# A change to a kernel

A Trainium2 kernel in raw Bass. Each change is traced through the code before it is run; then its result is given, and at the end why.

## The inputs

From the reference program:

~~~python
D_MODEL = 1024
BATCH = 1
SEQ = 256
DEPTH = 1
GRID_W = 64
CTX_LEN = 256
RET_HEADS = 8
RET_QK_DIM = 64
RET_V_DIM = 128
RET_QK_WIDTH = RET_HEADS * RET_QK_DIM
RET_V_WIDTH = RET_HEADS * RET_V_DIM
CHUNK = 128
ROPE_BASE = 10000.0
FOURIER_GROUPS = 4
FOURIER_GROUP_DIM = 128
FOURIER_WIDTH = FOURIER_GROUPS * FOURIER_GROUP_DIM
Q_OFF = 0
K_OFF = Q_OFF + RET_QK_WIDTH
V_OFF = K_OFF + RET_QK_WIDTH
G_OFF = V_OFF + RET_V_WIDTH
F_OFF = G_OFF + RET_V_WIDTH
IN_COLS = F_OFF + FOURIER_WIDTH
N_BRANCHES = 2
FFN_DIM = 2816
CONV_W = 3
N_MOD = 6
EPS = 1e-6
CHUNK_2 = 64
RMS_EPS = 1e-6
RW_HEADS = 8
RW_HEAD_DIM = 64
RW_WIDTH = RW_HEADS * RW_HEAD_DIM
RW_DECAY_LORA = 64
RW_AAA_LORA = 64
RW_GATE_LORA = 128
RW_GN_EPS = 64e-5
ML_HEADS = 4
ML_HEAD_DIM = 128
ML_WIDTH = ML_HEADS * ML_HEAD_DIM
ML_CONV = 4
ML_NORM_EPS = 1e-5
N_BRANCH = 2
PEER_HEADS = 8
PEER_KEYS = 128
PEER_EXPERTS = PEER_KEYS * PEER_KEYS
PEER_QDIM = 256
PEER_HALF = PEER_QDIM // 2
PEER_TOPK = 16
def setup_inputs(seed=0):
    out = dict(first_inputs(seed))
    for name, value in second_inputs(seed + 1).items():
        if name != "x":
            out[name + "_2"] = value
    return out
def setup_inputs(seed=0):
    import zlib
    import numpy as np
    out = dict(_drawn_inputs(seed))
    spreads = {}
    factors = {'b_mod': 2.731,
     'b_branch_gate': 36.556,
     'conv_b': 6.423,
     'norm1_g_2': 2.767,
     'rw_a0_2': 3.164,
     'rw_k_k_2': 64.0,
     'rw_k_a_2': 4.749,
     'rw_gn_w_2': 41.584,
     'rw_gn_b_2': 41.92,
     'ml_conv_q_b_2': 59.304,
     'ml_conv_k_b_2': 63.312,
     'ml_b_i_2': 64.0,
     'ml_norm_w_2': 39.84,
     'gate_b_2': 7.488,
     'norm2_g_2': 25.536,
     'final_g_2': 7.718}
    for name, (base, spread) in spreads.items():
        noise = np.random.default_rng([zlib.crc32(name.encode()), seed]).standard_normal(out[name].shape)
        drawn = base * np.exp(spread * noise) if base else spread * noise
        out[name] = __import__('jax').numpy.asarray(drawn.astype(out[name].dtype))
    for name, factor in factors.items():
        out[name] = (out[name] * factor).astype(out[name].dtype)
    return out
~~~

## The kernel

This version passes the check below. Parts that the changes do not touch are left out, as marked.

~~~python
from contextlib import ExitStack
import numpy as np
import concourse.bass as bass
from concourse import mybir
P = 128
D = 1024
KD = D // P
L = 256
RING = 3
LOOP = 6
F32 = mybir.dt.float32
F32R = mybir.dt.float32r
# ... lines 13 to 20 left out
PAGE = {}
NPAGES = 0
for _name, _n in PAGES:
    PAGE[_name] = NPAGES
    NPAGES += _n
MOD2 = 16
# ... lines 27 to 30 left out
TURN = {}
_t = 0
for _name, _n in TURNS:
    TURN[_name] = _t
    _t += _n
COLS = [("b_mod", 48), ("norm1_w", 8), ("b_bg", 16), ("norm2_w", 8), ("conv", 176), ("final_norm_w", 8),
        ("norm1_g_2", 8), ("mu", 14), ("w0", 4), ("a0", 4), ("k_k", 4), ("k_a", 4), ("r_k", 4), ("gn_w", 4),
        ("gn_b", 4), ("cqk", 40), ("ml_norm", 4), ("gate_b", 16), ("norm2_g", 8), ("dec_pair", 8), ("dec_row", 16),
        ("if_b", 2), ("eps6", 1), ("eps_gn", 1), ("eps_ml", 1)]
# ... lines 40 to 49 left out
    at, out = 0, {}
    for name, n in table:
        out[name] = (at, n)
        at += n
    return out, at
C1, N1 = widths(CONST1)
# ... lines 56 to 64 stand in the diff
 gram_mm x_init l_mm x_sb p1_sb x_mm xa_mm lv_sb u0_mm xa_sb s_sb sa_mm sa_sb ds_mm u0_sb y_mm y_sb y_ready
 xs_root x_in_psum subk_in key_sb key_mm selt_ready selt_mm oh_ready row_hot g_sb a_ready experts_done ach hn_cs
 hn_ln hn_root c_in cols_in lg_ready root1 hraw h_hi wctx_arg wctx w_q part_hi decay_arg conv_mid conv_u
 mqk_conv lf_abs lf_ln mqk_taps m_arg m_exp zs_ready kk_root scan_done w_exp g_arg g_exp row_square fg_in fin_sq
 fin_root dch part_in up_chain xfin a_chain mod2_in0 mod2_in1""".split()
def build(nc, t, out):
    with ExitStack() as ctx:
        S = {n: ctx.enter_context(nc.semaphore(n)) for n in dict.fromkeys(SEMS)}
        loaded = [ctx.enter_context(nc.semaphore(f"page_loaded{i}")) for i in range(RING)]
        acc_free = [S["acc_free0"], S["acc_free1"]]
        B0 = 16512
        def place(name, off, shape, dt=F32):
            return nc.alloc_sbuf_tensor_at(name, [P, *shape], dt, offset=B0 + 4 * off)
# ... lines 78 to 89 left out
        ps = ctx.enter_context(nc.psum_tensor("ps", [P, 8, 512], F32))
        def at(off, n, base=arena, **kw):
            v = base[:, off:off + n]
            return v.rearrange(kw.pop("r"), **kw) if kw else v
        def col(name, i=0, n=1):
            return cols[:, COL[name][0] + i:COL[name][0] + i + n]
# ... lines 96 to 105 left out
        def w3(off, a, b=L):
# ... lines 107 to 121 left out
        gates = w3(8704, 16)
# ... lines 123 to 129 left out
        oT = w3(25088, 8)
# ... lines 131 to 133 left out
        st_f = at(31232, 512)
        st_b = at(31744, 512)
# ... lines 136 to 139 left out
        zT = w3(16896, 4)
        mg = w3(14848, 8)
        sq_o = w3(29184, 8)
        sq = w3(8704, 8)
        uav = w3(27136, 4)
# ... lines 145 to 151 stand in the diff
        zd = w3(7168, 14)
        mqk_raw = w3(10752, 8, 259)
        mqk = w3(12832, 8)
        mv_tok = w3(14880, 2, 512)
        so = w3(15904, 4)
# ... lines 157 to 218 left out
        mod = small[:, 0:96].rearrange("p (m c) -> p m c", c=2)
        csil = small[:, 96:112].rearrange("p (k c) -> p k c", c=2)
# ... lines 221 to 224 left out
        gain2 = small[:, 184:192]
# ... lines 226 to 233 left out
        eps6, eps_gn, eps_ml = col("eps6"), col("eps_gn"), col("eps_ml")
        block = ctx.enter_context(nc.Block())
        @block.sync
        def _(sp):
# ... lines 238 to 241 left out
            sp.dma_start(xres[:], t["xT"][:, 0]).then_inc(S["x_in"], 16)
            sp.dma_start(xctx, t["xT"][:, 1]).then_inc(S["x_in"], 16)
            page(2)
            for p in range(RING, SPLIT0 + RING):
                sp.wait_ge(S["mod_used"], p - RING + 1)
                page(p)
            rounds = (NPAGES - SPLIT0) // RING - 1
            with sp.Fori(0, rounds) as i:
                for u in range(RING):
                    sp.wait_ge(S["lo_ready"], 2 * RING * i + (2 * u + 2))
                    page(SPLIT0 + RING + u, i)
            for p in range(SPLIT0 + RING + RING * rounds, NPAGES):
                sp.wait_ge(S["lo_ready"], 2 * (p - SPLIT0 - RING) + 2)
                page(p)
            for tt in range(2):
                sp.wait_ge(S["fin_out"], tt + 1)
                sp.dma_start(out[tt * P:(tt + 1) * P, :], fin[:, tt * 1024:(tt + 1) * 1024]).then_inc(S["out_dma"], 16)
            sp.wait_ge(S["out_dma"], 32)
        @block.gpsimd
        def _(pool):
            g = nc.gpsimd
# ... lines 263 to 292 stand in the diff
                g.tensor_tensor(decay[:, hh % 2], decay[:, hh % 2], c1("mask12"), ALU.mult).then_inc(S["decay_m"], 1)
            g.engine_nop().then_inc(S["ffn_ready"], 2)
            def gated_page(u, i=0):
                T, b = TURN["up"] + u, u % 2
                n = LOOP * i + u
                v = uav[:, 2 * b + 1, :]
                pool.wait_ge(S["gelu_done"], n + 1)
                pool.wait_ge(acc_free[T % 2], T // 2 + 1 + LOOP // 2 * i)
                g.tensor_tensor(v, ga[:, b, :], v, ALU.mult).then_inc(S["gated"], 1)
                pool.wait_ge(S["gated_hi"], n + 1)
                hi, lo = (ffn_r[q][:, bass.ds(n, 1), :].rearrange("p a n -> p (a n)") for q in range(2))
                g.tensor_tensor(lo, v, hi.bitcast(F32), ALU.subtract).then_inc(S["ffn_ready"], 1)
# ... lines 305 to 309 left out
            pool.wait_ge(S["x_new"], 2)
            g.memset(mqk_raw[:, :, 0:3], 0.0).then_inc(S["mqk_pad"], 1)
            pool.wait_ge(S["const2_in"], 16)
            pool.wait_ge(S["gram_sb"], 16)
            for lev in range(5):
                m = c2("levels")[:, lev * P:(lev + 1) * P].unsqueeze(1).to_broadcast([P, 4, P])
                for gr in range(4):
                    if lev:
                        pool.wait_ge(S["p1_mm"], 4 * (lev - 1) + gr + 1)
                    g.tensor_tensor(mt[:, 4 * gr:4 * gr + 4, :], gram[:, 4 * gr:4 * gr + 4, 0, :], m,
                                    ALU.mult).then_inc(S["mt_ready"], 1)
            def number(hh):
                pool.wait_ge(S["places"], hh + 1)
                e4 = [place_eq[hh % 2][:, 2 * c:2 * c + 2] for c in range(2)]
                for c in range(2):
                    g.tensor_tensor(e4[c], e4[c], topf[:, :, 2 * hh + c, :].unsqueeze(2).to_broadcast([P, 2, 16, 16]),
                                    ALU.mult).then_inc(S["place_no"], 1)
                e, steps = place_eq[hh % 2], 5 * hh + 2
                for m in (8, 4, 2):
                    pool.wait_ge(S["place_no"], steps)
                    g.tensor_tensor(e[:, :, :, 0:m], e[:, :, :, 0:m], e[:, :, :, m:2 * m], ALU.add).then_inc(S["place_no"], 1)
                    steps += 1
                pool.wait_ge(S["place_no"], steps)
                for c in range(2):
                    ins = g.tensor_tensor(selv[:, :, c, 16 * hh:16 * hh + 16], e4[c][:, :, :, 0], e4[c][:, :, :, 1], ALU.add)
                ins.then_inc(S["placed"], 1)
                pool.wait_ge(S["placed"], hh + 1)
            for u in range(8):
                for c in range(2 * (PAGE["wq"] + u + 1 - SPLIT0), 2 * (PAGE["wq"] + u + 2 - SPLIT0)):
                    pool.wait_ge(S["hi_ready"], c + 1)
                    g.tensor_tensor(piece[:, 1, c % 3], ring[:, (PAGE["wq"] + u + 1) % RING, c % 2],
                                    piece[:, 0, c % 3].bitcast(F32), ALU.subtract).then_inc(S["lo_ready"], 1)
# ... lines 342 to 345 left out
            def row_minus(i):
                for b in range(4):
                    if not isinstance(i, int):
                        pool.wait_ge(S["g_mm"], 8 * i + (2 * b - 6))
                    g.tensor_tensor(row_hot[b][:, 0:3], iota.unsqueeze(1).to_broadcast([P, 3, P]),
                                    selT[:, 0, bass.ds(16 * i + 4 * b, 3)].unsqueeze(2).to_broadcast([P, 3, P]),
                                    ALU.subtract).then_inc(S["row_minus"], 1)
            pool.wait_ge(S["selt_sb"], 2)
# ... lines 354 to 357 left out
        def _(pe):
# ... lines 359 to 371 left out
            def piece_in(c, i=0):
                pe.wait_ge(S["lo_ready"], c + 1 + 2 * LOOP * i)
# ... lines 374 to 377 left out
            def wide(p, T, rhs, ctx):
# ... lines 379 to 381 left out
                for s in range(2):
# ... lines 383 to 385 left out
                    for b, lhs in enumerate((h, hctx_r)[:1 + ctx]):
                        for e in range(2):
                            half = slice(e * P, (e + 1) * P)
                            for kk in range(4):
# ... lines 390 to 396 left out
                                if b == 0 and e == 0 and kk == 0:
                                    first.then_inc(S["piece_used"], 1)
                        if s == 1:
                            last.then_inc(S["acc_ready"], 1)
            def fm_piece(c, o, rhs, i=0):
                piece_in(c, i)
                for k in range(8):
                    first, last = three(o, part(c, k), (rhs[0][:, k, :], rhs[1][:, k, :]), k == 0, k == 7)
                    if k == 0:
                        first.then_inc(S["piece_used"], 1)
                return last
            def fm_page(p, T, rhs, i=0):
                turn(T, i)
                for s in range(2):
                    last = fm_piece(piece_of(p) + s, ps[:, T % 2, s * L:(s + 1) * L], rhs, i)
                last.then_inc(S["acc_ready"], 1)
# ... lines 413 to 420 left out
            def packed(name, T, K, rhs, tiles=8):
                for n in range(tiles * K):
# ... lines 423 to 429 left out
                    if n % 8 == 0:
                        first.then_inc(S["piece_used"], 1)
                    if tile % 2 == 1 and k == K - 1:
                        last.then_inc(S["acc_ready"], 1)
            def head_norm(src, sqb, pairs, weights, base, banks):
                for q in range(pairs):
                    mm(ps[:, banks[q], :], weights, src[:, 2 * q:2 * q + 2, :], start=True,
                       stop=True).then_inc(S["hn_mm"], 1)
                for q in range(pairs):
                    pe.wait_ge(S["hn_sq"], base + q + 1)
                    mm(ps[:, banks[pairs + q], :], weights, sqb[:, 2 * q:2 * q + 2, :], start=True,
                       stop=True).then_inc(S["hn_sqmm"], 1)
            def x_norm(n):
                pe.wait_ge(S["xs_sq"], n + 1)
                for k in range(8):
                    m = mm(ps[:, 2, 0:L], ones, sq[:, k, :], start=k == 0, stop=k == 7)
                m.then_inc(S["xs_mm"], 1)
            def mod_columns(g):
                pe.wait_ge(S["mrow_sb"], g + 1)
# ... lines 449 to 451 left out
            pe.wait_ge(S["c_silu"], 1)
            for g in range(4):
                for q in range(2):
                    p = 2 * g + q
                    pe.wait_ge(loaded[p % RING], 16 * (p // RING + 1))
                    for k in range(4):
                        m = mm(ps[0:2, 4 + g, :], csil[:, 4 * q + k, :], ring[:, p % RING, k // 2, 4 * (k % 2):4 * (k % 2) + 4, :],
                               start=p % 2 == 0 and k == 0, stop=q == 1 and k == 3)
                    m.then_inc(S["mod_used"], 1)
                if g == 1:
# ... lines 462 to 465 left out
                    m.then_inc(S["stat1"], 1)
# ... lines 467 to 470 left out
            def late_columns(half):
                pe.wait_ge(S["mod2_sum"], 8 * (half + 1))
                b, c = ((2, 32), (7, 0))[half]
                for j in range(16):
                    m = mm(ps[:, b, c + j:c + j + 1], mod_sum[:, j * P:(j + 1) * P], ones[:, 0:1], start=True, stop=True)
                m.then_inc(S["mod2_mm"], 1)
            pe.wait_ge(S["h_ready"], 8)
            fm_pages("q", 2, h)
            pe.wait_ge(S["h_ready"], 16)
            for u in range(2):
# ... lines 481 to 493 stand in the diff
                    r, j = (hh % 2) * 64, hh // 2
                    for tt in range(2):
# ... lines 496 to 503 stand in the diff
            def scores(n):
                r, j = (n % 2) * 64, n // 2
                if n >= 2:
                    pe.wait_ge(S["probs"], n - 1)
                for st in range(2):
                    m = mm(ps[:, 4 + n % 2, st * L:(st + 1) * L], qk[r:r + 64, 4 + j, st * P:(st + 1) * P],
                           qk[r:r + 64, j, :], start=True, stop=True)
                m.then_inc(S["scores"], 1)
            def outputs(n):
# ... lines 513 to 517 left out
                for st in range(2):
                    mm(o, v_tok[:, st, n * P:(n + 1) * P], probs[:, n % 2, st * L:(st + 1) * L], start=st == 0,
                       stop=False)
                mm(o, st_f[r:r + 64, j * P:(j + 1) * P], qdec[r:r + 64, j, :], start=False, stop=False)
                mm(o, st_b[r:r + 64, j * P:(j + 1) * P], qdec[r:r + 64, 4 + j, :], start=False,
# ... lines 523 to 525 left out
            pe.wait_ge(S["state_sb"], 2)
# ... lines 527 to 542 left out
            for gi in range(4):
                n = 0
                for lt in range(2):
                    for c in range(2):
                        m = mm(ps[:, 6 + gi // 2, (gi % 2) * L:(gi % 2 + 1) * L],
                               four_a[:, 2 * gi + lt, c * P:(c + 1) * P], dft_l[:, c, lt, :], start=n == 0, stop=n == 3)
                        n += 1
                if gi % 2 == 1:
# ... lines 551 to 556 stand in the diff
                mm(ps[:, (6, 7, 2, 3)[q], :], ones, sq_o[:, 2 * q:2 * q + 2, :], start=True,
                   stop=True).then_inc(S["hn_sqmm"], 1)
            pe.wait_ge(S["ret_ready"], 1)
            fm_pages("ro", 4, o_r)
            packed("fo", TURN["fo"], 4, z_r)
# ... lines 562 to 566 left out
            pe.wait_ge(S["ffn_ready"], 24)
# ... lines 568 to 574 left out
            for u in range(2):
                wide(PAGE["mv"] + u, TURN["mv"] + u, None, False)
            fm_pages("mo", 2, h)
            pe.wait_ge(S["const2_in"], 16)
# ... lines 579 to 585 left out
            m.then_inc(S["acc_ready"], 1)
# ... lines 587 to 652 left out
            for n in range(8):
                src, i = n // 2, n % 2
# ... lines 655 to 662 left out
            for n in range(16):
# ... lines 664 to 666 left out
                if n >= 4:
                    pe.wait_ge(S["gram_sb"], n - 3)
# ... lines 669 to 680 left out
            def first_product(q):
                g4 = 4 * (q % 4)
                pe.wait_ge(S["mt_ready"], q + 1)
# ... lines 684 to 689 left out
                m.then_inc(S["p1_mm"], 1)
# ... lines 691 to 784 left out
            for tt in range(2):
                pe.wait_ge(S["selt_ready"], tt + 1)
                pe.wait_ge(S["placed"], 8)
# ... lines 788 to 790 left out
            def scatter(i):
                for b in range(8):
# ... lines 793 to 802 left out
                    m.then_inc(S["g_mm"], 1)
            pe.wait_ge(S["selt_sb"], 2)
# ... lines 805 to 808 left out
            def up(e, c, i=0):
                turn(T0 + e, i)
                fm_piece(c, ps[:, (T0 + e) % 2, 0:L], h, i).then_inc(S["acc_ready"], 1)
            def down(e, c, i=0):
                piece_in(c, i)
                pe.wait_ge(S["a_ready"], e + 1 + LOOP * i)
                for tt in range(2):
                    tok = slice(tt * P, (tt + 1) * P)
                    for half in range(2):
# ... lines 818 to 822 left out
                        if tt == 0 and half == 0:
                            f.then_inc(S["piece_used"], 1)
# ... lines 825 to 838 left out
        def _(act):
            A = nc.scalar.activation
            steps = [0]
            def ac(ins):
                steps[0] += 1
                ins.then_inc(S["ach"], 1)
                act.wait_ge(S["ach"], steps[0])
            def split(p, i=0):
                for s in range(2):
                    c = 2 * (p - SPLIT0) + s
                    if s == 0:
                        act.wait_ge(loaded[p % RING], 16 * (p // RING + 1 + LOOP // RING * i))
                    if c >= 2 or not isinstance(i, int):
                        act.wait_ge(S["piece_used"], c - 1 + 2 * LOOP * i)
                    A(piece[:, 0, c % 3], ring[:, p % RING, s], ACT.Copy).then_inc(S["hi_ready"], 1)
            def stage(name, n, epilogue=None):
                rounds = n // LOOP if n >= 2 * LOOP else 0
                if rounds:
                    for u in range(LOOP):
                        split(PAGE[name] + u + 1)
                        epilogue(u, 0)
                    with act.Fori(1, rounds) as i:
                        for u in range(LOOP):
                            split(PAGE[name] + u + 1, i)
                            epilogue(u, i)
                for u in range(LOOP * rounds, n):
                    if PAGE[name] + u + 1 < NPAGES:
                        split(PAGE[name] + u + 1)
                    if epilogue:
                        epilogue(u, 0)
# ... lines 869 to 878 stand in the diff
                      scale=1.0 / n, bias=eps).then_inc(S["hn_ln"], 1)
                for q in range(pairs):
                    act.wait_ge(S["hn_ln"], base + q + 1)
                    A(sqb[:, 2 * q:2 * q + 2, :], sqb[:, 2 * q:2 * q + 2, :], ACT.Exp, scale=-0.5).then_inc(S["hn_root"], 1)
            def x_norm(n):
                act.wait_ge(S["x_new"], n + 1)
                A(sq, xres[:], ACT.Square).then_inc(S["xs_sq"], 1)
                act.wait_ge(S["xs_mm"], n + 1)
                ac(A(rs, ps[:, 2, 0:L], ACT.Ln, scale=1.0 / D, bias=eps6))
                A(rs, rs, ACT.Exp, scale=-0.5).then_inc(S["xs_root"], 1)
            act.dma_start(csil, t["cT"]).then_inc(S["c_in"], 16)
# ... lines 890 to 892 left out
            A(csil, csil, ACT.Silu).then_inc(S["c_silu"], 1)
            act.wait_ge(S["x_in"], 32)
# ... lines 895 to 897 left out
            A(lgpair, col("dec_pair", 0, 8), ACT.Exp)
            A(lgrow, col("dec_row", 0, 16), ACT.Exp).then_inc(S["lg_ready"], 1)
            act.wait_ge(S["stat1"], 1)
            ac(A(rs1, ps[:, 3, :], ACT.Ln, scale=1.0 / D, bias=eps6))
            A(rs1, rs1, ACT.Exp, scale=-0.5).then_inc(S["root1"], 1)
            act.dma_start(at(4096, N1), t["const1"]).then_inc(S["const1_in"], 16)
            split(SPLIT0)
            for n in range(16):
                c, k = n // 8, n % 8
                act.wait_ge(S["hraw"], n + 1)
                A((h, hctx_r)[c][0][:, k, :], (h_tmp, xctx)[c][:, k, :], ACT.Identity,
                  bias=mod[:, k, c:c + 1]).then_inc(S["h_hi"], 1)
            stage("q", 2, lambda u, i: evac(TURN["q"] + u, qraw[:, 2 * u:2 * u + 2, :]))
# ... lines 911 to 913 left out
            stage("k", 2, k_page)
            act.wait_ge(S["wctx_arg"], 1)
            A(small[:, 152:184], small[:, 152:184], ACT.Exp).then_inc(S["wctx"], 1)
            act.wait_ge(S["const1_in"], 16)
            for n in range(8):
                A(qdec[:, n, :], c1("pos_q")[:, (n // 4) * L:(n // 4 + 1) * L], ACT.Exp,
                  scale=lgpair[:, n:n + 1]).then_inc(S["w_q"], 1)
            def v_page(u, i):
                evac(TURN["v"] + 2 * u, v_tok[:, :, u * L:(u + 1) * L])
                evac(TURN["v"] + 2 * u + 1, vc_tok[:, :, u * L:(u + 1) * L])
# ... lines 924 to 932 stand in the diff
                    act.wait_ge(S["acc_ready"], T + 1)
                    for s in range(2):
                        m = 2 * u + s
                        a = A(dst[:, m, :], ps[:, T % 2, s * L:(s + 1) * L], ACT.Sigmoid, bias=col(bias, m))
                    a.then_inc(acc_free[T % 2], 1)
                return page
            def hi_part(pairs, src, dst, sem, base=0):
# ... lines 940 to 951 stand in the diff
                if n < 6:
                    decay_exp(n + 2)
            for n in range(4):
# ... lines 955 to 961 stand in the diff
            stage("fo", 2)
            hi_part(4, mg, mg_r[0], "part_in", 4)
            stage("wo", 4)
            act.wait_ge(S["x_new"], 1)
            act.dma_start(at(28672, N2), t["const2"]).then_inc(S["const2_in"], 16)
            x_norm(0)
            for k in range(8):
                act.wait_ge(S["hraw"], 16 + k + 1)
                A(h[0][:, k, :], sq[:, k, :], ACT.Identity, bias=mod[:, 24 + k, 0:1]).then_inc(S["h_hi"], 1)
            def gated_part(u, i):
                act.wait_ge(S["gated"], LOOP * i + (u + 1))
                A(ffn_r[0][:, bass.ds(LOOP * i + u, 1), :].rearrange("p a n -> p (a n)"), uav[:, 2 * (u % 2) + 1, :],
                  ACT.Copy).then_inc(S["gated_hi"], 1)
            def conv_page(u, i):
                T, b = TURN["up"] + u, u % 2
                n = LOOP * i + u
                act.wait_ge(S["acc_ready"], T + 1 + LOOP * i)
                act.wait_ge(S["ffn_ready"], n + 1)
# ... lines 980 to 988 left out
                A(ga[:, b, :], uav[:, 2 * b, :], ACT.Gelu_apprx_tanh).then_inc(S["gelu_done"], 1)
# ... lines 990 to 994 left out
            for k in range(8):
                act.wait_ge(S["hraw"], 24 + k + 1)
                A(h[0][:, k, :], sq[:, k, :], ACT.Copy).then_inc(S["h_hi"], 1)
            stage("lora", 1, lambda u, i: evac(TURN["lora"], zraw[:, 12:14, :]))
            stage("rkv", 6, lambda u, i: evac(TURN["rkv"] + u, zraw[:, 2 * u:2 * u + 2, :]))
            act.wait_ge(S["mqk_pad"], 1)
# ... lines 1001 to 1004 left out
            act.wait_ge(S["acc_ready"], T + 1)
            A(m_rows[0:4, 0, :], ps[0:4, T % 2, 0:L], ACT.Identity, bias=col("if_b", 0)[0:4])
            A(m_rows[0:4, 1, :], ps[0:4, T % 2, L:2 * L], ACT.Identity, bias=col("if_b", 1)[0:4]).then_inc(acc_free[T % 2], 1)
# ... lines 1008 to 1026 left out
            A(ucol, ps[:, 2, 0:8], ACT.Copy).then_inc(S["uc_sb"], 1)
            for n in range(4):
                act.wait_ge(S["bc_mm"], n + 1)
                A(m_bc[:, n, :], ps[:, 4 + n, :], ACT.Copy).then_inc(S["em_row"], 1)
# ... lines 1031 to 1040 left out
            for q in range(6):
                act.wait_ge(S["lora_mm"], q + 1)
                for e in range(2):
                    m = (2 * q + e) % 4
                    src = ps[:, 2 + q, e * L:(e + 1) * L]
# ... lines 1046 to 1063 left out
            for n in range(8):
                act.wait_ge(S["tok_mm"], n + 1)
                A((atok, btok, ktok, vtok)[n // 2][:, n % 2, :], ps[:, 2 + n % 6, :], ACT.Copy).then_inc(S["tok_sb"], 1)
            for q in range(20):
                act.wait_ge(S["p1_mm"], q + 1)
                if q >= 2:
                    act.wait_ge(S["x_mm"], q - 1)
                A(P1[q % 2], ps[:, 2 + q % 2, :].rearrange("p (a n) -> p a n", a=4), ACT.Copy).then_inc(S["p1_sb"], 1)
            for i in range(2):
                act.wait_ge(S["xa_mm"], i + 1)
                A(xat[:, :, i, :], ps[:, 2 + i, :].rearrange("p (a n) -> p a n", a=4), ACT.Copy).then_inc(S["xa_sb"], 1)
            for i in range(2):
                act.wait_ge(S["xa_mm"], i + 3)
                A(lv[:, i, :], ps[:, 4 + i, :], ACT.Copy).then_inc(S["lv_sb"], 1)
            for i in range(2):
                act.wait_ge(S["u0_mm"], i + 1)
                A(U0[:, i, :], ps[:, 6 + i, :], ACT.Copy).then_inc(S["u0_sb"], 1)
# ... lines 1081 to 1089 left out
            for k in range(8):
                act.wait_ge(S["hraw"], 32 + k + 1)
                A(h[0][:, k, :], sq[:, k, :], ACT.Copy).then_inc(S["h_hi"], 1)
            def key_evac(n):
                act.wait_ge(S["key_mm"], n + 1)
                A(s_sb[:, :, 2 * n:2 * n + 2, :].rearrange("p t g n -> p t (g n)"),
                  ps[:, 6 + n % 2, :].rearrange("p (t n) -> p t n", t=2), ACT.Copy).then_inc(S["key_sb"], 1)
# ... lines 1097 to 1106 left out
            for tt in range(2):
                act.wait_ge(S["selt_mm"], tt + 1)
                A(selT[:, :, tt * P:(tt + 1) * P], ps[:, 6 + tt, 0:384].rearrange("p (a n) -> p a n", a=3),
                  ACT.Copy).then_inc(S["selt_sb"], 1)
            def gates_out(i, b):
                act.wait_ge(S["g_mm"], 8 * i + (2 * b + 2))
                A(G[:, :, bass.ds(16 * i + 4 * b, 4)].rearrange("p e n -> p n e"),
                  ps[:, gate_banks[b % 4], :].rearrange("p (a n) -> p a n", a=4), ACT.Copy).then_inc(S["g_sb"], 1)
            def rows(i):
                for b in range(4):
                    r = row_hot[b][:, 0:3]
                    act.wait_ge(S["row_minus"], 4 * i + (b + 1))
# ... lines 1119 to 1128 left out
            def gelu(e, i=0):
                T = TURN["peer"] + e
                act.wait_ge(S["acc_ready"], T + 1 + LOOP * i)
# ... lines 1132 to 1148 left out
            for tt in range(2):
                act.wait_ge(S["fin_sq"], tt + 1)
                A(fstat[:, 2 + tt:3 + tt], fstat[:, tt:tt + 1], ACT.Sqrt, scale=1.0 / D, bias=eps6).then_inc(S["fin_root"], 1)
        @block.vector
        def _(dve):
            V = nc.vector
            TT, STT, TS = V.tensor_tensor, V.scalar_tensor_tensor, V.tensor_scalar
            steps = [0]
            def dv(ins):
                steps[0] += 1
                ins.then_inc(S["dch"], 1)
                dve.wait_ge(S["dch"], steps[0])
            def split(p, i=0):
                for s in range(2):
                    c = 2 * (p - SPLIT0) + s
                    dve.wait_ge(S["hi_ready"], c + 1 + 2 * LOOP * i)
                    TT(piece[:, 1, c % 3], ring[:, p % RING, s], piece[:, 0, c % 3].bitcast(F32),
                       ALU.subtract).then_inc(S["lo_ready"], 1)
            def stage(name, n, epilogue=None):
                rounds = n // LOOP if n >= 2 * LOOP else 0
                if rounds:
                    with dve.Fori(0, rounds) as i:
                        for u in range(LOOP):
                            split(PAGE[name] + u + 1, i)
                            if epilogue:
                                epilogue(u, i)
                for u in range(LOOP * rounds, n):
                    if PAGE[name] + u + 1 < NPAGES:
                        split(PAGE[name] + u + 1)
                    if epilogue:
                        epilogue(u, 0)
            parts = [0]
            def lo_part(pairs, src, dst, sem=None):
                for q in range(pairs):
                    parts[0] += 1
                    dve.wait_ge(S["part_hi"], parts[0])
                    sl = slice(2 * q, 2 * q + 2)
                    ins = TT(dst[1][:, sl, :], src[:, sl, :], dst[0][:, sl, :].bitcast(F32), ALU.subtract)
                    if q == pairs - 1 and sem:
# ... lines 1188 to 1199 stand in the diff
                    dv(TT(v, v, w, ALU.mult))
            his = [16]
            def x_norm(n, dst, gain, shift=None):
                dve.wait_ge(S["xs_root"], n + 1)
                sem = "xfin" if dst is xres else "hraw"
                for k in range(8):
                    STT(dst[:, k, :], xres[:, k, :], gain[:, k:k + 1], rs, ALU.mult, ALU.mult).then_inc(S[sem], 1)
                if dst is xres:
                    return
                for k in range(8):
                    his[0] += 1
                    dve.wait_ge(S["h_hi"], his[0])
                    STT(h[1][:, k, :], dst[:, k, :], 0.0 if shift is None else mod[:, shift + k, 0:1],
                        h[0][:, k, :].bitcast(F32), ALU.add, ALU.subtract).then_inc(S["h_new"], 1)
            dve.wait_ge(S["lg_ready"], 1)
            dv(TS(small[:, 128:152], small[:, 128:152], -1.0, None, ALU.mult))
            for g in range(4):
                dve.wait_ge(S["mod_used"], 2 * g + 2)
                V.tensor_copy(mrow[0:2, 512 * g:512 * g + 512], ps[0:2, 4 + g, :]).then_inc(S["mrow_sb"], 1)
            split(SPLIT0)
            dve.wait_ge(S["mod_cols"], 1)
            dv(TT(mod[:, 0:16, :], ps[:, 2, 0:32].rearrange("p (m c) -> p m c", c=2),
                  col("b_mod", 0, 16).unsqueeze(2).to_broadcast([P, 16, 2]), ALU.add))
            dv(TS(gain, mod[:, 8:16, :], 1.0, None, ALU.add))
            dv(TT(gain, gain, col("norm1_w", 0, 8).unsqueeze(2).to_broadcast([P, 8, 2]), ALU.mult))
# ... lines 1225 to 1229 left out
            for n in range(16):
# ... lines 1231 to 1233 left out
                STT(lo[:, k, :], (h_tmp, xctx)[c][:, k, :], mod[:, k, c:c + 1], hi[:, k, :].bitcast(F32), ALU.add,
                    ALU.subtract).then_inc(S["h_ready"], 1)
            dve.wait_ge(S["const1_in"], 16)
            TT(wctx, c1("pos_ctx", "p (t n) -> p t n", t=2), lgrow.unsqueeze(1).to_broadcast([P, 2, 16]),
               ALU.mult).then_inc(S["wctx_arg"], 1)
            stage("q", 2)
            stage("k", 2)
            stage("v", 4)
            stage("g", 4)
            def late_mod(half):
                dve.wait_ge(S["mod2_mm"], half + 1)
                b, c, m = ((2, 32, 16), (7, 0, 32))[half]
                return TT(mod[:, m:m + 16, 0], ps[:, b, c:c + 16], col("b_mod", m, 16), ALU.add)
# ... lines 1247 to 1252 stand in the diff
                dv(TT(qk[:, 2 * q:2 * q + 2, :], ps[:, 4 + q, :].rearrange("p (a n) -> p a n", a=2), sin, ALU.mult))
                dv(TT(qraw[:, 2 * q:2 * q + 2, :], qraw[:, 2 * q:2 * q + 2, :], cos, ALU.mult))
                TT(qk[:, 2 * q:2 * q + 2, :], qk[:, 2 * q:2 * q + 2, :], qraw[:, 2 * q:2 * q + 2, :],
                   ALU.add).then_inc(S["qk_ready"], 1)
            dve.wait_ge(S["wctx"], 1)
            for d, kw in enumerate((kw_f, kw_b)):
                for tt in range(2):
                    w = wctx[:, tt, 8 * d:8 * d + 8].unsqueeze(2).to_broadcast([P, 8, 64])
# ... lines 1261 to 1264 left out
            dve.wait_ge(S["w_q"], 8)
            dve.wait_ge(S["qk_ready"], 4)
            for d in range(2):
                TT(qdec[:, 4 * d:4 * d + 4, :], qdec[:, 4 * d:4 * d + 4, :], qk[:, 0:4, :], ALU.mult).then_inc(S["qdec"], 1)
            def decay_arg(n):
# ... lines 1270 to 1281 stand in the diff
                if n >= 2:
                    dve.wait_ge(S["out_mm"], n - 1)
                TT(probs[:, n % 2, :], ps[:, 4 + n % 2, :], decay[:, n % 2, :], ALU.mult).then_inc(S["probs"], 1)
                if n < 6:
                    dve.wait_ge(S["probs"], n + 1)
                    decay_arg(n + 2)
# ... lines 1288 to 1294 stand in the diff
                TT(oT[:, sl, :], oT[:, sl, :], sg[:, sl, :], ALU.mult).then_inc(S["part_in"], 1)
            lo_part(4, oT, o_r, "ret_ready")
            def merge(names, pages, gate, dst, dst_r):
                for b, name in enumerate(names):
                    def page(u_, i):
                        turns = 4 // pages[b]
                        for u in range(turns * u_, turns * (u_ + 1)):
                            T = TURN[name] + u
                            dve.wait_ge(S["acc_ready"], T + 1)
                            v = ps[:, T % 2, :].rearrange("p (a n) -> p a n", a=2)
                            g2 = gate[:, 8 * b + 2 * u:8 * b + 2 * u + 2, :]
                            d2 = dst[:, 2 * u:2 * u + 2, :]
                            if b == 0:
                                TT(d2, v, g2, ALU.mult).then_inc(acc_free[T % 2], 1)
                            else:
                                TT(g2, v, g2, ALU.mult).then_inc(acc_free[T % 2], 1)
                                dve.wait_ge(acc_free[T % 2], T // 2 + 1)
                                TT(d2, d2, g2, ALU.add).then_inc(S["part_in"], 1)
                    stage(name, pages[b], page)
                lo_part(4, dst, dst_r, "mg_ready")
            def residual(name, gate=None):
                def add(u, i=0):
                    T = TURN[name] + u
                    dve.wait_ge(S["acc_ready"], T + 1)
# ... lines 1319 to 1334 left out
                V.engine_nop().then_inc(S["x_new"], 1)
# ... lines 1336 to 1338 left out
            def conv_page(u, i):
# ... lines 1340 to 1343 left out
                for s in range(2):
                    x, y = ps[:, T % 2, s * L:(s + 1) * L], uav[:, 2 * b + s, :]
                    STT(y[:, 1:], x[:, :L - 1], cols[:, bass.ds(8 * LOOP * i + (c0 + 4 * s), 1)], y[:, 1:], ALU.mult,
                        ALU.add).then_inc(S["up_chain"], 1)
# ... lines 1348 to 1355 left out
            V.engine_nop().then_inc(S["x_new"], 1)
# ... lines 1357 to 1383 left out
            TS(r[:, 6, :], r[:, 6, :], -1.0, 88.0, ALU.mult, ALU.min).then_inc(S["rows_done"], 1)
# ... lines 1385 to 1472 left out
            for n in range(16):
                g4 = n // 4
                dve.wait_ge(S["gram_mm"], n + 1)
                TT(gram[:, n].rearrange("p a s -> p (a s)"), ps[:, 2 + n % 4, :], c2("mask4"), ALU.mult).then_inc(S["gram_sb"], 1)
                if n % 4 == 3:
# ... lines 1478 to 1483 left out
                    dve.wait_ge(S["gram_sb"], n + 1)
                    dv(TT(T4, gram[:, n - 3:n + 1, 0, :], c2("m1t").unsqueeze(1).to_broadcast([P, 4, P]), ALU.mult))
                    TT(X4, X4, idb, ALU.add)
                    TT(T4, T4, idb, ALU.add).then_inc(S["x_init"], 1)
            V.memset(states[:, 0], 0.0).then_inc(S["s_sb"], 1)
            for q in range(20):
# ... lines 1490 to 1493 left out
                TT(XT[:, g4:g4 + 4, :], XT[:, g4:g4 + 4, :], ps[:, 6 + q % 2, :].rearrange("p (a n) -> p a n", a=4),
                   ALU.add).then_inc(S["x_sb"], 1)
            dve.wait_ge(S["u0_sb"], 2)
            for n in range(4):
# ... lines 1498 to 1501 left out
                TT(sa[rr, i, :].rearrange(by_row, e=2, v=64),
                   ps[rr, 2:4, 256 * c:256 * c + 256].rearrange("p e (j v) -> p e j v", v=64),
                   U0[rr, i, :].rearrange(by_row, e=2, v=64), ALU.add).then_inc(S["sa_sb"], 1)
# ... lines 1505 to 1523 left out
            V.engine_nop().then_inc(S["part_in"], 1)
            V.engine_nop().then_inc(S["part_in"], 1)
# ... lines 1526 to 1545 left out
            def select(hh, i=0):
# ... lines 1547 to 1560 left out
                if hh >= 2:
                    dve.wait_ge(S["placed"], hh - 1)
                TT(place_eq[hh % 2], iota[:, 0:16].unsqueeze(1).unsqueeze(1).to_broadcast([P, 4, 16, 16]),
                   place_f.rearrange("p c t n -> p (c t) n").unsqueeze(3).to_broadcast([P, 4, 16, 16]),
                   ALU.is_equal).then_inc(S["places"], 1)
                dve.wait_ge(S["places"], hh + 1)
            for hh in range(8):
                select(hh)
            for tt in range(2):
                gv = selv[:, tt, 2, :].rearrange("p (h k) -> p h k", h=8)
                TT(gv, best[:, tt], best[:, tt, :, 0:1].to_broadcast([P, 8, 16]), ALU.subtract).then_inc(S["g_arg"], 1)
# ... lines 1572 to 1574 left out
                TT(gv, gv, gsm[:, 0:8].unsqueeze(2).to_broadcast([P, 8, 16]), ALU.mult).then_inc(S["selt_ready"], 1)
            def onehots(i):
                for b in range(8):
                    if not (isinstance(i, int) and b < 4):
                        dve.wait_ge(S["g_mm"], 8 * i + (b - 3))
# ... lines 1580 to 1585 left out
            dve.wait_ge(S["selt_sb"], 2)
# ... lines 1587 to 1610 left out
            for tt in range(2):
# ... lines 1612 to 1614 left out
                STT(f.rearrange("p (a n) -> p a n", a=2), ps[:, 2 + 2 * tt:4 + 2 * tt, :], fstat[:, 2 + tt:3 + tt],
                    fgrow.rearrange("p (a n) -> p a n", a=2), ALU.mult, ALU.mult).then_inc(S["fin_out"], 1)
# ... lines 1617 to 1726 left out
~~~

## The check

Each version is built for the chip and then run in the instruction-level simulator with its race detector on. The run must end, and the outputs must be finite and agree with the reference within bounds. A version can fail by a data race, a semaphore race, a deadlock, NaN or inf, wrong values, a read of memory that it has not written, or a refusal by the build. The simulator fills memory that was never written with NaN and refuses most reads of bytes that still belong to an earlier tile. The race detector takes semaphore waits and drains, with what follows from them, as order. Queue order serves between TensorE's matmuls and transposes, except in the row-tile case below; on another engine it does not order a compute instruction's write after an earlier compute instruction's read, whatever the distance. It also counts as data races, when nothing orders them, two engines on one PSUM bank and 32-partition quadrant, reads included; two matmuls from different row tiles of one tiling mode into one bank and quadrant; and two Pool instructions in which different Q7 cores both read or both write the same 16 partitions, the cores being counted from each operand's start partition. A wait on an engine's compute instruction covers its earlier compute instructions. Most reads of SBUF or PSUM bytes last written under another tensor's name are refused, padding included.

## Change 1, to the kernel above

~~~diff
--- before.py
+++ after.py
@@ -56,9 +56,9 @@
 C2, N2 = widths(CONST2)
 PCONST = [("ident", 128), ("ones", 128), ("bones", 128), ("iota", 128)]
 CP, NP_ = widths(PCONST)
-SEMS = """acc_free0 acc_free1 x_in mod_used lo_ready fin_out out_dma c_silu stat1 acc_ready mod2_mm mod2_step mod2_sum
- const1_in decay_exp decay_m ffn_ready gelu_done gated gated_hi x_new mqk_pad const2_in gram_sb p1_mm mt_ready
- places place_no placed hi_ready g_mm row_minus selt_sb piece_used hn_mm hn_sq hn_sqmm xs_sq xs_mm mrow_sb
+SEMS = """acc_free0 acc_free1 x_in mod_used lo_ready fin_out out_dma c_silu stat1 mod2_step mod2_mm mod2_sum const1_in
+ decay_exp decay_m ffn_ready gelu_done gated gated_hi x_new mqk_pad const2_in gram_sb p1_mm mt_ready places
+ place_no placed hi_ready g_mm row_minus selt_sb piece_used acc_ready hn_mm hn_sq hn_sqmm xs_sq xs_mm mrow_sb
  pconst_in sq1 mod_cols h_ready perm_mm kw_ready state_mm qk_ready probs scores o_sb out_mm state_sb qdec
  fourier1 four_sb fourier2 z_sb ret_ready mg_ready h_new rows_done uc_mm bc_mm mqk_silu uc_sb m_probs ms_mm
  em_row m_h nd_mm ym_ready lora_tanh lora_mm kk_sq lora_act kk_mm bon_in bon_mm alpha_ready tok_sb tok_mm
@@ -145,7 +145,7 @@
         ga = w3(28160, 2)
         ffn_t = at(16384, 256)
         mrow = at(14848, 2048)
-        mod_w = [at(off, 2048) for off in (8704, 10752, 2048, 25088)]
+        mod_w = [at(off, 2048) for off in (8704, 10752)]
         mod_sum = at(27136, 2048)
         zraw = w3(0, 14)
         zs = w3(3584, 14)
@@ -263,30 +263,24 @@
             def mod_page(b, n):
                 pool.dma_start(mod_w[b], t["mod2"][n]).then_inc(S[("mod2_in0", "mod2_in1")[b % 2]], 16)
             pool.wait_ge(S["c_silu"], 1)
-            for half in range(2):
-                if half == 0:
-                    pool.wait_ge(S["stat1"], 1)
-                else:
-                    pool.wait_ge(S["acc_ready"], TURN["v"] + 8)
-                for b in range(2):
-                    mod_page(2 * half + b, 8 * half + b)
-                if half == 1:
+            pool.wait_ge(S["stat1"], 1)
+            mod_page(0, 0)
+            mod_page(1, 1)
+            for n in range(MOD2):
+                b, w = n % 2, mod_w[n % 2].rearrange("p (k n) -> p k n", k=8)
+                pool.wait_ge(S[("mod2_in0", "mod2_in1")[b]], 16 * (n // 2 + 1))
+                g.tensor_tensor(w, w, csil[:, :, 0:1].to_broadcast([P, 8, L]), ALU.mult).then_inc(S["mod2_step"], 1)
+                if n == 8:
                     pool.wait_ge(S["mod2_mm"], 1)
-                for n in range(8):
-                    b = 2 * half + n % 2
-                    pool.wait_ge(S[("mod2_in0", "mod2_in1")[n % 2]], 16 * (4 * half + n // 2 + 1))
-                    w = mod_w[b].rearrange("p (k n) -> p k n", k=8)
-                    steps = 4 * (8 * half + n)
-                    g.tensor_tensor(w, w, csil[:, :, 0:1].to_broadcast([P, 8, L]), ALU.mult).then_inc(S["mod2_step"], 1)
-                    for s, k in enumerate((4, 2, 1)):
-                        pool.wait_ge(S["mod2_step"], steps + s + 1)
-                        dst = mod_sum[:, n * L:(n + 1) * L].unsqueeze(1) if k == 1 else w[:, 0:k, :]
-                        ins = g.tensor_tensor(dst, w[:, 0:k, :], w[:, k:2 * k, :], ALU.add)
-                        ins.then_inc(S["mod2_step" if k > 1 else "mod2_sum"], 1)
-                    pool.wait_ge(S["mod2_sum"], 8 * half + n + 1)
-                    g.engine_nop().then_inc(S["mod2_step"], 1)
-                    if n < 6:
-                        mod_page(b, 8 * half + n + 2)
+                for s, k in enumerate((4, 2, 1)):
+                    pool.wait_ge(S["mod2_step"], 4 * n + s + 1)
+                    dst = mod_sum[:, n % 8 * L:(n % 8 + 1) * L].unsqueeze(1) if k == 1 else w[:, 0:k, :]
+                    ins = g.tensor_tensor(dst, w[:, 0:k, :], w[:, k:2 * k, :], ALU.add)
+                    ins.then_inc(S["mod2_step" if k > 1 else "mod2_sum"], 1)
+                pool.wait_ge(S["mod2_sum"], n + 1)
+                g.engine_nop().then_inc(S["mod2_step"], 1)
+                if n + 2 < MOD2:
+                    mod_page(b, n + 2)
             pool.wait_ge(S["const1_in"], 16)
             for hh in range(8):
                 pool.wait_ge(S["decay_exp"], hh + 1)
@@ -481,13 +475,15 @@
                 wide(PAGE["k"] + u, TURN["k"] + 2 * u, h, True)
             for u in range(4):
                 wide(PAGE["v"] + u, TURN["v"] + 2 * u, None, True)
+                if u == 1:
+                    late_columns(0)
             fm_pages("g", 4, h)
-            late_columns(0)
             fm_pages("f", 2, h)
             pe.wait_ge(S["const1_in"], 16)
             for q in range(4):
                 mm(ps[:, 4 + q, :], c1("perm"), qraw[:, 2 * q:2 * q + 2, :], start=True,
                    stop=True).then_inc(S["perm_mm"], 1)
+            fm_page(PAGE["bg"], TURN["bg"], h)
             pe.wait_ge(S["kw_ready"], 1)
             for d, kw in enumerate((kw_f, kw_b)):
                 for hh in range(8):
@@ -496,8 +492,8 @@
                         m = mm(ps[r:r + 64, 2 + d, j * P:(j + 1) * P], kw[:, tt, hh * 64:(hh + 1) * 64],
                                vc_tok[:, tt, hh * P:(hh + 1) * P], start=tt == 0, stop=tt == 1)
                 m.then_inc(S["state_mm"], 1)
-            for u in range(8):
-                if u == 7:
+            for u in range(1, 6):
+                if u == 2:
                     pe.wait_ge(S["qk_ready"], 4)
                     late_columns(1)
                 fm_page(PAGE["bg"] + u, TURN["bg"] + u, h)
@@ -551,6 +547,8 @@
                     m.then_inc(S["fourier2"], 1)
             for q in range(4):
                 mm(ps[:, 2 + q, :], ones, oT[:, 2 * q:2 * q + 2, :], start=True, stop=True).then_inc(S["hn_mm"], 1)
+            for u in range(6, 8):
+                fm_page(PAGE["bg"] + u, TURN["bg"] + u, h)
             pe.wait_ge(S["z_sb"], 2)
             for q in range(4):
                 pe.wait_ge(S["hn_sq"], q + 1)
@@ -869,10 +867,12 @@
             def evac(T, dst, func=ACT.Copy, src=slice(0, 512), i=0, per=0, **kw):
                 act.wait_ge(S["acc_ready"], T + 1 + 2 * per * i)
                 A(dst, ps[:, T % 2, src], func, **kw).then_inc(acc_free[T % 2], 1)
-            def head_norm(src, sqb, pairs, base, banks, n, eps):
+            def head_norm(src, sqb, pairs, base, banks, n, eps, between=None):
                 for q in range(pairs):
                     act.wait_ge(S["hn_cs"], base + q + 1)
                     A(sqb[:, 2 * q:2 * q + 2, :], src[:, 2 * q:2 * q + 2, :], ACT.Square).then_inc(S["hn_sq"], 1)
+                if between:
+                    between()
                 for q in range(pairs):
                     act.wait_ge(S["hn_sqmm"], base + q + 1)
                     A(sqb[:, 2 * q:2 * q + 2, :], ps[:, banks[q], :].rearrange("p (a n) -> p a n", a=2), ACT.Ln,
@@ -924,9 +924,6 @@
             stage("v", 4, v_page)
             stage("g", 4, lambda u, i: evac(TURN["g"] + u, sg[:, 2 * u:2 * u + 2, :], ACT.Silu))
             stage("f", 2, lambda u, i: evac(TURN["f"] + u, fT[:, 2 * u:2 * u + 2, :]))
-            for d, st in enumerate((st_f, st_b)):
-                act.wait_ge(S["state_mm"], d + 1)
-                A(st, ps[:, 2 + d, :], ACT.Copy).then_inc(S["state_sb"], 1)
             def sigmoids(name, dst, bias):
                 def page(u, i=0):
                     T = TURN[name] + u
@@ -940,12 +937,23 @@
                 for q in range(pairs):
                     act.wait_ge(S[sem], base + q + 1)
                     A(dst[:, 2 * q:2 * q + 2, :], src[:, 2 * q:2 * q + 2, :], ACT.Copy).then_inc(S["part_hi"], 1)
-            stage("bg", 8, sigmoids("bg", gates, "b_bg"))
+            bg_sigmoids = sigmoids("bg", gates, "b_bg")
+            def bg_page(u):
+                split(PAGE["bg"] + u + 1)
+                bg_sigmoids(u)
+            act.wait_ge(S["mod2_sum"], MOD2)
+            bg_page(0)
+            for d, st in enumerate((st_f, st_b)):
+                act.wait_ge(S["state_mm"], d + 1)
+                A(st, ps[:, 2 + d, :], ACT.Copy).then_inc(S["state_sb"], 1)
+            for u in range(1, 5):
+                bg_page(u)
             def decay_exp(n):
                 act.wait_ge(S["decay_arg"], n + 1)
                 A(decay[:, n % 2, :], decay[:, n % 2, :], ACT.Exp).then_inc(S["decay_exp"], 1)
             decay_exp(0)
             decay_exp(1)
+            bg_page(5)
             for n in range(8):
                 act.wait_ge(S["out_mm"], n + 1)
                 A(oT[:, n, :], ps[:, 6 + n % 2, 0:L], ACT.Copy).then_inc(S["o_sb"], 1)
@@ -955,7 +963,7 @@
                 act.wait_ge(S["fourier1"], n + 1)
                 A(four_a[:, 2 * n:2 * n + 2, :], ps[:, 2 + n, :].rearrange("p (a n) -> p a n", a=2),
                   ACT.Copy).then_inc(S["four_sb"], 1)
-            head_norm(oT, sq_o, 4, 0, (6, 7, 2, 3), 128, eps6)
+            head_norm(oT, sq_o, 4, 0, (6, 7, 2, 3), 128, eps6, lambda: (bg_page(6), bg_page(7)))
             hi_part(2, zT, z_r[0], "z_sb")
             hi_part(4, oT, o_r[0], "part_in")
             stage("ro", 4)
@@ -1188,12 +1196,14 @@
                         ins.then_inc(S[sem], 1)
             def turn_read(T):
                 dve.wait_ge(acc_free[T % 2], T // 2 + 1)
-            def head_norm(src, sqb, pairs, base, banks, n):
+            def head_norm(src, sqb, pairs, base, banks, n, between=None):
                 for q in range(pairs):
                     v = src[:, 2 * q:2 * q + 2, :]
                     dve.wait_ge(S["hn_mm"], base + q + 1)
                     STT(v, ps[:, banks[q], :].rearrange("p (a n) -> p a n", a=2), -1.0 / n, v, ALU.mult,
                         ALU.add).then_inc(S["hn_cs"], 1)
+                if between:
+                    between()
                 for q in range(pairs):
                     v, w = src[:, 2 * q:2 * q + 2, :], sqb[:, 2 * q:2 * q + 2, :]
                     dve.wait_ge(S["hn_root"], base + q + 1)
@@ -1247,6 +1257,8 @@
             late_mod(0)
             stage("f", 2)
             for q in range(4):
+                if q == 2:
+                    split(PAGE["bg"] + 1)
                 cos = c1("cosq" if q < 2 else "cosk").unsqueeze(1).to_broadcast([P, 2, L])
                 sin = c1("sinq" if q < 2 else "sink").unsqueeze(1).to_broadcast([P, 2, L])
                 dve.wait_ge(S["perm_mm"], q + 1)
@@ -1270,12 +1282,16 @@
                 d = decay[:, n % 2, :]
                 dv(TS(d, c1("dist_f"), lgrow[:, n:n + 1], None, ALU.mult))
                 STT(d, c1("dist_b"), lgrow[:, 8 + n:9 + n], d, ALU.mult, ALU.add).then_inc(S["decay_arg"], 1)
-            stage("bg", 8)
-            dv(late_mod(1))
-            dv(TS(gain2, mod[:, 32:40, 0], 1.0, None, ALU.add))
-            TT(gain2, gain2, col("norm2_w", 0, 8), ALU.mult)
-            decay_arg(0)
-            decay_arg(1)
+            def bg_page(u):
+                split(PAGE["bg"] + u + 1)
+            for u in range(1, 6):
+                bg_page(u)
+                if u == 3:
+                    dv(late_mod(1))
+                    dv(TS(gain2, mod[:, 32:40, 0], 1.0, None, ALU.add))
+                    TT(gain2, gain2, col("norm2_w", 0, 8), ALU.mult)
+                if u >= 4:
+                    decay_arg(u - 4)
             for n in range(8):
                 dve.wait_ge(S["scores"], n + 1)
                 dve.wait_ge(S["decay_m"], n + 1)
@@ -1288,7 +1304,7 @@
             for q in range(2):
                 dve.wait_ge(S["fourier2"], q + 1)
                 V.tensor_copy(zT[:, 2 * q:2 * q + 2, :], ps[:, 6 + q, :].rearrange("p (a n) -> p a n", a=2)).then_inc(S["z_sb"], 1)
-            head_norm(oT, sq_o, 4, 0, (2, 3, 4, 5), 128)
+            head_norm(oT, sq_o, 4, 0, (2, 3, 4, 5), 128, lambda: (bg_page(6), bg_page(7)))
             lo_part(2, zT, z_r)
             for q in range(4):
                 sl = slice(2 * q, 2 * q + 2)
~~~

### Trace

1. The diff, hunk by hunk.
 - SEMS: `acc_ready` and `mod2_step` change place in the list; the set of names is the same.
 - `mod_w`: four buffers become two, at words 8704 and 10752 (2048 words each).
 - Pool: two halves become one loop of 16 pages over two buffers; the `acc_ready` wait goes; semaphores `mod2_in0/1`, `mod2_step`, `mod2_sum`, `mod2_mm`.
 - PE: `late_columns(0)` (bank 2, columns 32 to 47) moves after v page 1; bg page 0 moves before the `kw_ready` wait; pages 1 to 5 follow the states, with `late_columns(1)` (bank 7) at u == 2; pages 6 and 7 follow the `hn_mm` matmuls.
 - ACT: `head_norm` gains `between`; the state copies move after bg page 0; there is a new wait on `mod2_sum` 16; bg pages 1 to 4 come before `decay_exp(0)` and `decay_exp(1)`, page 5 after them, pages 6 and 7 inside `head_norm`.
 - DVE: `head_norm` gains `between`; `split(bg+1)` sits inside the rope loop at q == 2; pages 1 to 5 carry `late_mod(1)` at u == 3 and `decay_arg` at u >= 4; pages 6 and 7 sit inside `head_norm`.

2. Pool loop. Page n uses b = n % 2 and waits for 16 * (n // 2 + 1) on its semaphore: n = 0 waits 16, n = 8 waits 80, n = 15 waits 128. Each buffer gets eight DMAs of 16, total 128. `mod2_step` gains one from the product, two from the k = 4 and k = 2 adds and one from the nop: four per page, so `4 * n + s + 1` matches. The next load into the buffer is issued after `pool.wait_ge(S["mod2_sum"], n + 1)`, so the last read of `w` is complete. Counts close.

3. Does `mod_sum` get overwritten early? Page 8 writes columns 0 to 255 again. `if n == 8: pool.wait_ge(S["mod2_mm"], 1)` stands before its adds, and `late_columns(0)` posts that after all sixteen matmuls that read `mod_sum`. Closed.

4. Does that wait form a cycle? `late_columns(0)` waits `mod2_sum` 8, which Pool reaches with pages 0 to 7, needing only `c_silu`, `stat1` and DMAs. Pool then waits for PE's v page 1, which does not depend on pages 8 to 15. No cycle.

5. Gates. `gates = w3(8704, 16)` covers words 8704 to 12799, exactly the two `mod_w` buffers, which now serve all sixteen pages. ACT's `act.wait_ge(S["mod2_sum"], MOD2)` precedes `bg_page(0)`, the first writer of gates, so Pool's reads are complete. Some other users of this range in the middle stages are defined in left-out lines.

6. Banks. `late_columns(0)` writes bank 2; the next printed writers there are the state matmuls, behind `kw_ready`. DVE posts that after the `late_mod(0)` read and the rope loop. `late_columns(1)` writes bank 7, which `perm` filled; `pe.wait_ge(S["qk_ready"], 4)` makes DVE's rope reads complete first. `late_mod(1)` reads bank 7 before DVE's first `probs` increment. The waits at the head of `outputs` are left out, so that one edge is not shown, though an output product consumes `probs`.

7. Piece order for the bg pages. Write B = PAGE["bg"] - SPLIT0. Page bg+j owns pieces 2(B+j) and 2(B+j)+1. ACT posts `hi_ready` once for each piece; DVE waits `hi_ready` at c + 1. The last trip of stage f splits page bg+0 on both engines, so ACT stands at `hi_ready` = 2B + 2.

8. Start of bg. ACT: after `mod2_sum` 16, `bg_page(0)` splits bg+1. Its second piece needs `piece_used` 2B + 2, that is, both pieces of page bg+0 started. PE now runs bg page 0 right after the perm matmuls and before `kw_ready`, so nothing on DVE's later list is needed. DVE's `split(PAGE["bg"] + 1)` at q == 2 therefore gets `hi_ready` 2B + 4. Had PE kept page 0 after `kw_ready`, DVE would have stalled there; the move closes it.

9. Next, ACT waits for `state_mm` 1 and 2. PE posts these after `kw_ready`, which DVE gives after the rope loop. ACT then runs `bg_page(1)` to `bg_page(4)`, splitting bg+2 to bg+5. `split(bg+5)` needs PE to have started page bg+4, whose low part DVE made in its own `bg_page(3)`. DVE's `late_mod(1)` at u == 3 waits `mod2_mm` 2, which PE posts before page 2 and which needs `qk_ready` 4 and `mod2_sum` 16, both already reached. The chain advances.

10. The end of this stretch, by hand. After ACT's `bg_page(4)`, `hi_ready` stands at 2(B+5) + 2 = 2B + 12. ACT's next instructions are `decay_exp(0)`, waiting `decay_arg` 1, then `decay_exp(1)`, waiting `decay_arg` 2, and only then `bg_page(5)`, which splits bg+6.

11. DVE over the same stretch. u = 4: `split(bg+5)`, then `decay_arg(0)`; `decay_arg` becomes 1 and ACT's `decay_exp(0)` runs. u = 5: `bg_page(u)` comes first, so DVE enters `split(bg+6)`. Its first piece is c = 2(B+6) = 2B + 12, and it waits `hi_ready` >= 2B + 13. Only afterwards does `decay_arg(1)` run.

12. Is another increment available for either wait? `decay_arg` is incremented only by the final STT of `decay_arg(n)`, on DVE; `dv` increments `dch`. `hi_ready` comes from ACT's `split`, one increment per piece, and Pool and DVE only wait on it in the printed lines. So DVE needs 2B + 13 from an ACT instruction placed after `decay_exp(1)`, and ACT needs `decay_arg` 2 from a DVE instruction placed after `split(bg+6)`. Each engine's waits hold its own later instructions, so neither moves.

13. Could `bg_page` mean a different page on one engine? Both define `split(PAGE["bg"] + u + 1)`. DVE's u = 5 is bg+6 and ACT's u = 4 is bg+5, so the off-by-one is real. All lines from `bg_page(0)` to `bg_page(5)` on ACT, and the DVE loop, are printed. The cycle stands.

14. Consequences. PE can finish page bg+5, since its pieces are split on both engines, but its second bank release behind ACT's sigmoid of page 5 never arrives; SP's ring stops, and Pool stops at `decay_exp` 2. The later places, pages 6 and 7 inside the two `head_norm` calls, have matching order on ACT, DVE and PE but are never reached.

15. Weighing. The unprinted users of words 8704 to 12799 and the `outputs` waits leave only possible races. The two-engine wait cycle at `decay_arg` 2 against `hi_ready` 2B + 13 holds on every schedule, before any output is written. The forecast is a hang.

Verdict before the run: it deadlocks (chance of passing: 3 in 100).

### Result

The version deadlocked.

~~~text
DeadlockException: Deadlock detected!
simulate(): machine quiescent with 53 timeline(s) still parked — deadlock:
  core 0 I-11400: parked on SemWait { wait: SyncWait { sync_type: semaphore, id: 104, ant_name: Some("lo_ready"), wait_mode: sem_ge_reg, wait_value: None, wait_reg: Some("SP_tmp_130") }, receive_overhead_ns: 0 }
  core 0 I-2171: parked on SemWait { wait: SyncWait { sync_type: semaphore, id: 148, ant_name: Some("probs"), wait_mode: sem_ge_imm, wait_value: Some(1), wait_reg: None }, receive_overhead_ns: 29 }
  core 0 I-334: parked on SemWait { wait: SyncWait { sync_type: semaphore, id: 113, ant_name: Some("decay_exp"), wait_mode: sem_ge_imm, wait_value: Some(2), wait_reg: None }, receive_overhead_ns: 35 }
[cut]
~~~

## Trying a fix

Steps 10 to 12 found this fault. Pool is parked on `decay_exp` 2, PE likely on `probs` 1 in a left-out wait of `outputs`, and SP on `lo_ready`. All follow from `decay_arg(1)` standing behind `split(bg+6)` at u == 5.

~~~diff
--- before.py
+++ after.py
@@ -1291,6 +1291,7 @@
                     dv(TS(gain2, mod[:, 32:40, 0], 1.0, None, ALU.add))
                     TT(gain2, gain2, col("norm2_w", 0, 8), ALU.mult)
-                if u >= 4:
-                    decay_arg(u - 4)
+                if u == 4:
+                    decay_arg(0)
+                    decay_arg(1)
             for n in range(8):
                 dve.wait_ge(S["scores"], n + 1)
~~~

DVE now posts `decay_arg` 2 before it waits for `hi_ready` 2B + 13, so ACT passes both `decay_exp` calls and reaches `bg_page(5)`, whose split feeds DVE. The two calls stand back to back as in the passing version, and their `dch` counts keep their order. Pages 6 and 7 have matching order on three engines. The risk is a race that the hang hid: left-out users of the `mod_w` range, or of storage that `h` must keep until page 7. Chance of passing: 85 in 100.

The patched version passed the check.

The run confirms that the two waits no longer close a cycle and that no race shows in the simulator; the patched version was not run on a chip. It cures the fault and adds no wait. It gives up only the placing of `decay_arg(1)` after `split(bg+6)`. By the code, ACT's `bg_page(5)` could instead stand between `decay_exp(0)` and `decay_exp(1)`. The try guessed at a left-out wait in `outputs` and marked it likely. The printed wait in `scores` asks for the same `probs` 1 at n == 2, so the message does not tell which of the two holds PE; either follows from the cycle.

## Why change 1 failed

The deciding lines are printed: ACT and DVE each take their waits in order, and two queues whose waits close a cycle never move. Before the change, both engines finished `stage("bg", 8)` before either decay step, so the two exchanges could not interleave. A chip would hang too; the Trainium skill's page on debugging hangs names an unsatisfiable set of semaphore waits as a cause.

The trace in hindsight. Steps 10 to 12 decided the case, and 2B + 12 and 2B + 13 recount correctly. One slip: step 14 says "its second bank release behind ACT's sigmoid of page 5"; `sigmoids` increments `acc_free` once a page, after both halves.

Step 5 left open other users of words 8704 to 12799, and step 6 the waits in `outputs`; both rested on left-out lines. The patched version keeps those parts and passes, which settles them for the simulator. It also keeps the bg page 0 move of step 8 and the `head_norm` ordering of step 14.

To carry over. When one stage is cut into pages interleaved with a second producer and consumer pair on two engines, write both queues side by side with semaphore values. Check that for each page and each exchange the two engines take them in an order without a cycle.
